# Start-up of the fused block: the full-height spread of c, filler matmuls that keep the PE clock up, and the constant set-up that goes with them

A Trainium2 kernel in raw Bass, reviewed for correctness before it was run.

## The reference

~~~python
import math
import jax, jax.numpy as jnp
from jax import lax
import numpy as np
D_MODEL = 2048
BATCH = 1
SEQ = 512
DEPTH = 1
HEAD_DIM = 128
MIX_WIDTH = D_MODEL
N_RET_HEADS = MIX_WIDTH // HEAD_DIM // 2
N_DIFF_HEADS = MIX_WIDTH // HEAD_DIM // 2
RET_DK = HEAD_DIM
RET_DV = HEAD_DIM
RET_WIDTH = N_RET_HEADS * RET_DV
DIFF_DQK = HEAD_DIM // 2
DIFF_DV = HEAD_DIM
DIFF_WIDTH = N_DIFF_HEADS * DIFF_DV
D_FF = 4 * D_MODEL
RET_CHUNK = 128
Q_BLOCK = 128
ROPE_THETA = 500000.0
RET_THETA = 10000.0
DIFF_ROT_DIM = DIFF_DQK // 4
NORM_EPS = 1e-6
GN_EPS = 1e-5
IN_SPLITS = (RET_WIDTH, RET_WIDTH, RET_WIDTH, RET_WIDTH,
             N_DIFF_HEADS * 2 * DIFF_DQK, N_DIFF_HEADS * 2 * DIFF_DQK, DIFF_WIDTH)
IN_WIDTH = sum(IN_SPLITS)
kernel_name = "hybrid_retention_diffattn_block"
def lambda_init(layer_idx):
    return 0.8 - 0.6 * math.exp(-0.3 * layer_idx)
def rms_norm(x, w, eps=NORM_EPS):
    xf = x.astype(jnp.float32)
    y = xf * lax.rsqrt(jnp.mean(xf * xf, axis=-1, keepdims=True) + eps)
    return (y * w.astype(jnp.float32)).astype(x.dtype)
def modulate(h, shift, scale):
    return h * (1.0 + scale[:, None, :]) + shift[:, None, :]
def rotary(x, rot_dim, base):
    T = x.shape[-2]
    pos = jnp.arange(T, dtype=jnp.float32)
    inv = base ** (-jnp.arange(0, rot_dim, 2, dtype=jnp.float32) / rot_dim)
    ang = pos[:, None] * inv[None, :]
    cos = jnp.cos(ang).astype(x.dtype)
    sin = jnp.sin(ang).astype(x.dtype)
    half = rot_dim // 2
    x1 = x[..., :half]
    x2 = x[..., half:rot_dim]
    return jnp.concatenate([x1 * cos - x2 * sin, x2 * cos + x1 * sin, x[..., rot_dim:]], axis=-1)
def retention_chunkwise(q, k, v, log_gamma):
    B, H, T, dk = q.shape
    dv = v.shape[-1]
    C = RET_CHUNK
    NC = T // C
    idx = jnp.arange(C, dtype=jnp.float32)
    rel = idx[:, None] - idx[None, :]
    lg = log_gamma[:, None, None]
    decay = jnp.where(rel[None] >= 0, jnp.exp(jnp.maximum(rel, 0.0)[None] * lg), 0.0)
    xi = jnp.exp((idx + 1.0)[None, :] * log_gamma[:, None])
    zeta = jnp.exp((C - 1.0 - idx)[None, :] * log_gamma[:, None])
    chunk_decay = jnp.exp(C * log_gamma)
    def to_chunks(t):
        return t.reshape(B, H, NC, C, t.shape[-1]).transpose(2, 0, 1, 3, 4)
    def step(S, inp):
        qc, kc, vc = inp
        inner = jnp.einsum('bhid,bhjd->bhij', qc, kc) * decay[None]
        o = jnp.einsum('bhij,bhjv->bhiv', inner, vc)
        o = o + jnp.einsum('bhid,bhdv->bhiv', qc, S) * xi[None, :, :, None]
        S = S * chunk_decay[None, :, None, None] + jnp.einsum(
            'bhjd,bhjv->bhdv', kc * zeta[None, :, :, None], vc)
        return S, o
    S0 = jnp.zeros((B, H, dk, dv), jnp.float32)
    _, o = lax.scan(step, S0, (to_chunks(q), to_chunks(k), to_chunks(v)))
    return o.transpose(1, 2, 0, 3, 4).reshape(B, H, T, dv)
def diff_attention(q, k, v, lam):
    T = q.shape[3]
    nb = T // Q_BLOCK
    scale = DIFF_DQK ** -0.5
    kpos = jnp.arange(T)
    def block(i):
        qb = lax.dynamic_slice_in_dim(q, i * Q_BLOCK, Q_BLOCK, axis=3)
        s = jnp.einsum('bhcqd,bhckd->bhcqk', qb, k) * scale
        qpos = i * Q_BLOCK + jnp.arange(Q_BLOCK)
        mask = kpos[None, :] <= qpos[:, None]
        s = jnp.where(mask, s, -jnp.inf)
        p = jax.nn.softmax(s, axis=-1)
        a = p[:, :, 0] - lam * p[:, :, 1]
        return jnp.einsum('bhqk,bhkd->bhqd', a, v)
    o = lax.map(block, jnp.arange(nb))
    B, H = q.shape[0], q.shape[1]
    return o.transpose(1, 2, 0, 3, 4).reshape(B, H, T, v.shape[-1])
def setup_inputs(seed: int = 0) -> dict:
    key = jax.random.key(seed)
    ks = jax.random.split(key, 18)
    f32 = jnp.float32
    x = jax.random.normal(ks[0], (BATCH, SEQ, D_MODEL), f32)
    c = jax.random.normal(ks[1], (BATCH, D_MODEL), f32)
    w_ada = jax.random.normal(ks[2], (DEPTH, D_MODEL, 6 * D_MODEL), f32) * (0.5 * D_MODEL ** -0.5)
    b_ada = jax.random.normal(ks[3], (DEPTH, 6 * D_MODEL), f32) * 0.02
    norm1_w = 1.0 + 0.05 * jax.random.normal(ks[4], (DEPTH, D_MODEL), f32)
    norm2_w = 1.0 + 0.05 * jax.random.normal(ks[5], (DEPTH, D_MODEL), f32)
    w_in = jax.random.normal(ks[6], (DEPTH, D_MODEL, IN_WIDTH), f32) * D_MODEL ** -0.5
    ret_gn_w = 1.0 + 0.05 * jax.random.normal(ks[7], (DEPTH, RET_WIDTH), f32)
    diff_lq1 = 0.1 * jax.random.normal(ks[8], (DEPTH, DIFF_DQK), f32)
    diff_lk1 = 0.1 * jax.random.normal(ks[9], (DEPTH, DIFF_DQK), f32)
    diff_lq2 = 0.1 * jax.random.normal(ks[10], (DEPTH, DIFF_DQK), f32)
    diff_lk2 = 0.1 * jax.random.normal(ks[11], (DEPTH, DIFF_DQK), f32)
    diff_subln_w = 1.0 + 0.05 * jax.random.normal(ks[12], (DEPTH, DIFF_WIDTH), f32)
    w_out = jax.random.normal(ks[13], (DEPTH, MIX_WIDTH, D_MODEL), f32) * MIX_WIDTH ** -0.5
    w_mlp1 = jax.random.normal(ks[14], (DEPTH, D_MODEL, D_FF), f32) * D_MODEL ** -0.5
    w_mlp2 = jax.random.normal(ks[15], (DEPTH, D_FF, D_MODEL), f32) * D_FF ** -0.5
    final_norm_w = 1.0 + 0.05 * jax.random.normal(ks[16], (D_MODEL,), f32)
    return {"x": x, "c": c, "w_ada": w_ada, "b_ada": b_ada, "norm1_w": norm1_w,
            "norm2_w": norm2_w, "w_in": w_in, "ret_gn_w": ret_gn_w,
            "diff_lq1": diff_lq1, "diff_lk1": diff_lk1, "diff_lq2": diff_lq2,
            "diff_lk2": diff_lk2, "diff_subln_w": diff_subln_w, "w_out": w_out,
            "w_mlp1": w_mlp1, "w_mlp2": w_mlp2, "final_norm_w": final_norm_w}
def reference(x, c, w_ada, b_ada, norm1_w, norm2_w, w_in, ret_gn_w, diff_lq1, diff_lk1,
              diff_lq2, diff_lk2, diff_subln_w, w_out, w_mlp1, w_mlp2, final_norm_w):
    B, T, _ = x.shape
    f32 = jnp.float32
    log_gamma = jnp.log(1.0 - 2.0 ** (-5.0 - jnp.arange(N_RET_HEADS, dtype=f32)))
    split_pts = list(np.cumsum(IN_SPLITS)[:-1])
    silu_c = jax.nn.silu(c)
    for l in range(DEPTH):
        mod = silu_c @ w_ada[l] + b_ada[l]
        sh1, sc1, g1, sh2, sc2, g2 = jnp.split(mod, 6, axis=-1)
        h = modulate(rms_norm(x, norm1_w[l]), sh1, sc1)
        proj = h @ w_in[l]
        rq, rk, rv, rg, dq, dk, dv = jnp.split(proj, split_pts, axis=-1)
        def heads(t, d):
            return t.reshape(B, T, -1, d).transpose(0, 2, 1, 3).astype(f32)
        rq_h = rotary(heads(rq, RET_DK), RET_DK, RET_THETA)
        rk_h = rotary(heads(rk, RET_DK), RET_DK, RET_THETA) * (RET_DK ** -0.5)
        rv_h = heads(rv, RET_DV)
        y_ret = retention_chunkwise(rq_h, rk_h, rv_h, log_gamma)
        mu = jnp.mean(y_ret, axis=-1, keepdims=True)
        var = jnp.mean(jnp.square(y_ret - mu), axis=-1, keepdims=True)
        y_ret = (y_ret - mu) * lax.rsqrt(var + GN_EPS)
        y_ret = y_ret.transpose(0, 2, 1, 3).reshape(B, T, RET_WIDTH) * ret_gn_w[l].astype(f32)
        y_ret = y_ret * jax.nn.silu(rg.astype(f32))
        dq_h = dq.reshape(B, T, N_DIFF_HEADS, 2, DIFF_DQK).transpose(0, 2, 3, 1, 4).astype(f32)
        dk_h = dk.reshape(B, T, N_DIFF_HEADS, 2, DIFF_DQK).transpose(0, 2, 3, 1, 4).astype(f32)
        dq_h = rotary(dq_h, DIFF_ROT_DIM, ROPE_THETA)
        dk_h = rotary(dk_h, DIFF_ROT_DIM, ROPE_THETA)
        dv_h = heads(dv, DIFF_DV)
        lam_init = lambda_init(l)
        lam = (jnp.exp(jnp.sum(diff_lq1[l].astype(f32) * diff_lk1[l].astype(f32)))
               - jnp.exp(jnp.sum(diff_lq2[l].astype(f32) * diff_lk2[l].astype(f32)))
               + lam_init)
        y_dif = diff_attention(dq_h, dk_h, dv_h, lam)
        y_dif = y_dif * lax.rsqrt(jnp.mean(y_dif * y_dif, axis=-1, keepdims=True) + GN_EPS)
        y_dif = y_dif.transpose(0, 2, 1, 3).reshape(B, T, DIFF_WIDTH)
        y_dif = y_dif * diff_subln_w[l].astype(f32) * (1.0 - lam_init)
        mixed = jnp.concatenate([y_ret, y_dif], axis=-1).astype(x.dtype) @ w_out[l]
        x = x + g1[:, None, :] * mixed
        h2 = modulate(rms_norm(x, norm2_w[l]), sh2, sc2)
        mlp = jnp.square(jax.nn.relu(h2 @ w_mlp1[l])) @ w_mlp2[l]
        x = x + g2[:, None, :] * mlp
    return rms_norm(x, final_norm_w)
_drawn_inputs = setup_inputs
def setup_inputs(seed=0):
    import zlib
    import numpy as np
    out = dict(_drawn_inputs(seed))
    spreads = {}
    factors = {'norm1_w': 3.733,
     'ret_gn_w': 8.0,
     'diff_lq1': 5.977,
     'diff_lk1': 64.0,
     'diff_lq2': 64.0,
     'diff_subln_w': 32.2,
     'norm2_w': 8.0,
     'diff_lk2': 8.0}
    for name, (base, spread) in spreads.items():
        noise = np.random.default_rng([zlib.crc32(name.encode()), seed]).standard_normal(out[name].shape)
        drawn = base * np.exp(spread * noise) if base else spread * noise
        out[name] = __import__('jax').numpy.asarray(drawn.astype(out[name].dtype))
    for name, factor in factors.items():
        out[name] = (out[name] * factor).astype(out[name].dtype)
    return out
~~~

## The kernel before

This version passed the check below.

Parts that the change does not touch are left out, as marked.

~~~python
from contextlib import ExitStack
import numpy as np
import concourse.bass as bass
from concourse import mybir
F32 = mybir.dt.float32
F32R = mybir.dt.float32r
BF16 = mybir.dt.bfloat16
ALU = mybir.AluOpType
ACT = mybir.ActivationFunctionType
AX_X = mybir.AxisListType.X
P128 = 128
D = 2048
TOK = 512
KT = D // P128
TB = TOK // P128
HD = 128
NRET = 8
NDIF = 8
DQK = HD // 2
FF = 4 * D
HALF = D // 2
NORM_EPS = 1e-6
GN_EPS = 1e-5
LAM_INIT = 0.8 - 0.6
QK_SCALE = float(DQK) ** -0.5
SQUARE_TOP = 1.8446e19
MEAN_TOP = 2.658e36
FLOOR = -3.0e38
SPARE_OUT, SPARE_UP = 4, 6
LN_SCALE = 2.0 ** -64
SILU_SET, LN_EXP_SET = 18, 6
BLOCKS = 8
CHUNK = BLOCKS * P128
NRAW = 4
NW = 2
NADA = 2
NADA_1 = 4
MLP_GROUPS = FF // P128 // BLOCKS
EARLY = 4
FIRST = KT
C_DIF = FIRST + 6 * EARLY + 8 * (NRET - 1 - EARLY)
C_OUT = C_DIF + 6 * NDIF
C_MLP = C_OUT + 2 * KT
PER_GROUP = 4 * BLOCKS
N_CHUNKS = C_MLP + PER_GROUP * MLP_GROUPS
A_RET = 2 * KT
NORM_BLOCKS = ((0, 1, 2, 3), (0, 1), (2, 3), (0, 1), (2, 3))
OWN_SQUARES = (0, 6)
PE_SQUARES = (8, 10, 12)
ADDED_SQUARES = tuple(m for m in range(1, KT) if m not in PE_SQUARES)
FIRST_SUMS = len(ADDED_SQUARES) + 1
NORM_SQUARES = (FIRST_SUMS, FIRST_SUMS + KT - 1, FIRST_SUMS + KT - 1)
TAIL_SUMS, TAIL_SQUARES = FIRST_SUMS + KT - 1, KT + 1
# ... lines 54 to 71 left out
ADA_LAST = (0, 1, 1, 2, 0, 0)
COLS_6, COLS_8, COLS_LAST = sum(ADA_6), sum(ADA_8), sum(ADA_LAST)
C_LOOP = EARLY * COLS_6
C_LAST = C_LOOP + (NRET - 1 - EARLY) * COLS_8
C_GATE2 = C_LAST + COLS_LAST
assert C_GATE2 == 3 * KT
WHOLE = (1, 3, 4, 6, 7, 9, 11, 12, 14)
SPLIT = tuple(k for k in range(KT) if k not in WHOLE)
Y_SPLITS = ((2, 3, 4), (5, 6, 7), (8, 9), (10, 11, 12), (13, 14), (), (15,))
STRIP = [0, 512, 896, 1152]
STRIPS = 1280
ROWS = [0, 128, 384, 768]
V_B1, V_B, V_N1, V_N2, V_FIN, V_HEAD = 0, 32, 96, 112, 128, 144
N_VEC = 160
# ... lines 86 to 117 left out
def block_kernel(nc, x_t, c, ada, weights, vecs, lams, rot, decay, ident_in, mask_in, out):
    with ExitStack() as ctx:
        def sb(name, shape, dt=F32):
            return ctx.enter_context(nc.sbuf_tensor(name, shape, dt))
        def sem(name):
            return ctx.enter_context(nc.semaphore(name))
# ... lines 124 to 128 left out
        act_lo = act_lo_at.enter_context(nc.sbuf_tensor("act_lo", [P128, KT, TOK], F32R))
# ... lines 130 to 150 left out
        def in_turn(*groups):
            made = []
            for i, group in enumerate(groups):
                stack = ctx if i == len(groups) - 1 else ExitStack()
                made += [stack.enter_context(nc.sbuf_tensor(name, shape, dt)) for name, shape, dt in group]
                if stack is not ctx:
                    stack.close()
            return made
# ... lines 159 to 171 left out
        def sbh(name, shape, dt=F32):
            return heads.enter_context(nc.sbuf_tensor(name, shape, dt))
        ada_sb = sbh("ada_sb", [P128, NADA, D])
        silu_c = sbh("silu_c", [P128, D])
        rot_sb = sbh("rot_sb", [P128, 2, TOK])
        decay_sb = sbh("decay_sb", [P128, TOK])
# ... lines 178 to 182 left out
        ada_3 = ada_3_at.enter_context(nc.sbuf_tensor("ada_3", [P128, D], F32))
# ... lines 184 to 203 left out
        lam_sum = sbh("lam_sum", [P128, 2])
        lam_exp = sbh("lam_exp", [P128, 2])
        scores_seen = sbh("scores_seen", [P128, 1])
        heads.close()
        u_hi = sb("u_hi", [P128, BLOCKS, TOK], F32R)
        u_lo = sb("u_lo", [P128, BLOCKS, TOK], F32R)
        relu = sb("relu", [P128, 2, TOK])
        usq = sb("usq", [P128, 2, TOK])
        bank = [ctx.enter_context(nc.psum_tensor(f"bank{i}", [P128, TOK], F32)) for i in range(8)]
        ps_a, ps_b, ps_c, ps_d = bank[4:8]
        c_landed, vec_landed = sem("c_landed"), sem("vec_landed")
        lam_landed, ident_landed, mask_landed = sem("lam_landed"), sem("ident_landed"), sem("mask_landed")
        rot_landed, decay_landed = sem("rot_landed"), sem("decay_landed")
        raw_landed = [sem(f"raw_landed{i}") for i in range(NRAW)]
        ada_landed = [sem(f"ada_landed{i}") for i in range(NADA_1)]
        half_landed = [sem(f"half_landed{i}") for i in range(4)]
        x_landed = [sem(f"x_landed{i}") for i in range(KT // 2)]
        hi_ready, lo_ready, chunk_done = sem("hi_ready"), sem("lo_ready"), sem("chunk_done")
        const_ready, setup_ready = sem("const_ready"), sem("setup_ready")
        c_spread, silu_ready = sem("c_spread"), sem("silu_ready")
        half_dotted, dot_done = sem("half_dotted"), sem("dot_done")
        first_sq, own_sq = sem("first_sq"), sem("own_sq")
        scale_ready, modr_ready = sem("scale_ready"), sem("modr_ready")
        first_done = sem("first_done")
        lam_dotted, lam_exped, lam_ready = sem("lam_dotted"), sem("lam_exped"), sem("lam_ready")
        sq_ready, ssq_ready = sem("sq_ready"), sem("ssq_ready")
        mean_done, tok_v_ready, tok_r_ready = sem("mean_done"), sem("tok_v_ready"), sem("tok_r_ready")
        spread_done, r_all_ready = sem("spread_done"), sem("r_all_ready")
        hf_ready, h_ready = sem("hf_ready"), sem("h_ready")
        act_hi_ready, act_ready = sem("act_hi_ready"), sem("act_ready")
        q_read, k_read, q_ready, k_ready = sem("q_read"), sem("k_read"), sem("q_ready"), sem("k_ready")
        v_ready, gate_ready, y_ret_ready = sem("v_ready"), sem("gate_ready"), sem("y_ret_ready")
        v_summed, v_mean_ready = sem("v_summed"), sem("v_mean_ready")
        scores_done, scores2_done, strips_ready = sem("scores_done"), sem("scores2_done"), sem("strips_ready")
        v_turned, v_tok_ready = sem("v_turned"), sem("v_tok_ready")
        o_done, o_ready = sem("o_done"), sem("o_ready")
        sq_head_ready, var_done, ve_ready = sem("sq_head_ready"), sem("var_done"), sem("ve_ready")
        ln_ready, rs0_ready, rs_ready = sem("ln_ready"), sem("rs0_ready"), sem("rs_ready")
        newton, half_ready, turned = sem("newton"), sem("half_ready"), sem("turned")
        rotated_hi, rotated = sem("rotated_hi"), sem("rotated")
        wide_read = sem("wide_read")
        sq_lo_ready = sem("sq_lo_ready")
        y_part_ready, y_dif_ready, root_gated = sem("y_part_ready"), sem("y_dif_ready"), sem("root_gated")
# ... lines 247 to 260 left out
        def _(sp):
# ... lines 262 to 276 left out
            def load_ada_half(i):
                to = ada_at(i // 2)[:, i % 2 * HALF:(i % 2 + 1) * HALF]
                sp.dma_start(to, ada[i]).then_inc(half_landed[i], 16)
            def load_phase(h, s0, slots):
# ... lines 281 to 289 left out
            for p in range(KT // 2):
                sp.dma_start(xy[:, 2 * p:2 * p + 2], x_t[:, 2 * p:2 * p + 2]).then_inc(x_landed[p], 16)
            for k in range(KT):
                if k == 0:
# ... lines 294 to 299 left out
                if k == 1:
                    sp.dma_start(lam_in, lams.partition_broadcast(P128)).then_inc(lam_landed, 16)
                    sp.dma_start(mask_f, mask_in).then_inc(mask_landed, 16)
            load_raw(Count(FIRST))
# ... lines 304 to 318 left out
            for s in range(C_OUT, C_MLP):
                if C_OUT + 4 <= s < C_OUT + 12:
                    p = s - C_OUT - 4
                    sp.wait_ge(act_ready, KT + 2 * p + 2)
                    sp.dma_start(xy[:, 2 * p:2 * p + 2], x_t[:, 2 * p:2 * p + 2]).then_inc(x_landed[p], 16)
                load_raw(Count(s))
                m = (s - C_OUT - 4) // 2
# ... lines 326 to 331 left out
            for part in range(2):
                for half in range(2):
                    cols = slice(half * HALF, (half + 1) * HALF)
                    for tb, scaled in ((2 * part, scaled_v), (2 * part + 1, scaled_s)):
                        sp.wait_ge(scaled, 2 * part + half + 1)
# ... lines 337 to 339 left out
        def _(pe):
            def split_products(pairs, s, done=chunk_done):
                w = w_place(s)
                pe.wait_ge(hi_ready, made(s))
                for i, acc, hi, lo, first, _, ready in pairs:
                    if ready is not None:
                        pe.wait_ge(*ready)
                    stationary = w_hi[:, w, i * P128:(i + 1) * P128]
# ... lines 348 to 350 left out
                for i, acc, hi, _, _, last, _ in pairs:
                    mm = pe.matmul(acc, w_lo[:, w, i * P128:(i + 1) * P128], hi, start=False, stop=last)
                if done is not None:
                    mm.then_inc(done, 1)
            def tile_chunk(s, b, half):
# ... lines 356 to 358 left out
            def first_chunk(k):
                w = w_place(Count(k))
                def product(i, weight, moving, start=False, stop=False):
                    return pe.matmul(bank[i][:], weight[:, w, i * P128:(i + 1) * P128], moving[:, k], start=start, stop=stop)
                pe.wait_ge(hi_ready, made(Count(k)))
                pe.wait_ge(act_hi_ready, k + 1)
                for i in range(BLOCKS):
                    if k == 0 and bank[i] is ps_b:
                        pe.wait_ge(r_all_ready, 1)
                    product(i, w_hi, act_hi, start=k == 0)
                pe.wait_ge(act_ready, SPLIT.index(k) + 1)
                if k < KT - 1:
                    for i in range(BLOCKS):
                        product(i, w_hi, act_lo)
                    pe.wait_ge(lo_ready, made(Count(k)))
                    for i in range(BLOCKS):
                        mm = product(i, w_lo, act_hi)
                    mm.then_inc(chunk_done, 1)
                else:
                    pe.wait_ge(lo_ready, made(Count(k)))
                    for i in range(BLOCKS):
                        product(i, w_hi, act_lo)
                        product(i, w_lo, act_hi, stop=True).then_inc(*((first_done, 1) if i < BLOCKS - 1 else (chunk_done, 1)))
            def spread_c():
                pe.wait_ge(c_landed, 16)
                for i in range(4):
                    pe.matmul(bank[i][:], ones[0:1], silu_c[0:1, i * TOK:(i + 1) * TOK], start=True, stop=True)\
                        .then_inc(c_spread, 1)
            def first_sums():
                for n, m in enumerate(PE_SQUARES + (None,)):
                    if m is None:
                        pe.wait_ge(ssq_ready, FIRST_SUMS)
                    else:
                        pe.wait_ge(first_sq, first_squares(m))
                    for tb in range(TB):
                        tokens = slice(tb * P128, (tb + 1) * P128)
                        mm = pe.matmul(ps_a[:, tb:tb + 1], ssq[:, tokens] if m is None else square_at(m)[:, tokens], inv_d[:],
                                       start=n == 0 and tb == 0, stop=m is None, skip_group_check=True)
                mm.then_inc(mean_done, 1)
            def whole_chunk(k):
                pe.wait_ge(raw_landed[k % NRAW], 16 * (k // NRAW + 1))
                pe.wait_ge(h_ready, WHOLE.index(k) + 1)
                for i in range(BLOCKS):
                    mm = pe.matmul(bank[i][:], raw[:, k % NRAW, i * P128:(i + 1) * P128], xy[:, k],
                                   start=k == 0, stop=k == KT - 1)
                mm.then_inc(chunk_done, 1)
            def quad_chunk(s, j, ready0):
                split_products([(i, bank[i % 4][:], act_hi[:, 2 * j + i // 4], act_lo[:, 2 * j + i // 4],
                                 j == 0 and i < 4, j == 7 and i >= 4,
                                 (act_ready, ready0 + 2 * j + i // 4 + 1) if i % 4 == 0 else None)
                                for i in range(BLOCKS)], s)
            def tile_part(s, b, half, part, done, between=None, at=BLOCKS):
                cols = half_tokens(part)
                def pairs(blocks):
                    return [(i, bank[b][:, cols], act_hi[:, 8 * half + i, cols], act_lo[:, 8 * half + i, cols],
                             half == 0 and i == 0, half == 1 and i == BLOCKS - 1, None) for i in blocks]
                w = w_place(s)
                pe.wait_ge(hi_ready, made(s))
                for i, acc, hi, lo, first, _, _ in pairs(range(BLOCKS)):
                    if i == at:
# ... lines 419 to 421 left out
                    pe.matmul(acc, stationary, lo, start=False, stop=False)
                if between is not None and at == BLOCKS:
                    between()
                pe.wait_ge(lo_ready, made(s))
                for i, acc, hi, _, _, last, _ in pairs(range(BLOCKS)):
                    mm = pe.matmul(acc, w_lo[:, w, i * P128:(i + 1) * P128], hi, start=False, stop=last)
                if done is not None:
                    mm.then_inc(done, 1)
            def quad_part(s, j, part, between, done, early=None):
# ... lines 431 to 433 left out
                for k in (2 * j, 2 * j + 1):
                    if early is not None and k % 2 == 1:
                        early()
                    pe.wait_ge(act_hi_half_ready if part == 0 else act_hi_ready, hi_count + k + 1)
                    for moving, ready, count in ((act_hi, None, 0),
                                                 (act_lo, act_half_ready if part == 0 else act_ready, lo_count + k + 1)):
                        if ready is not None:
                            pe.wait_ge(ready, count)
                        for t in range(4):
                            i = 4 * (k % 2) + t
                            pe.matmul(bank[t][:, cols], w_hi[:, w, i * P128:(i + 1) * P128], moving[:, k, cols],
                                      start=part == 0 and k == 0 and ready is None, stop=False)
                if between is not None:
                    between()
                pe.wait_ge(lo_ready, made(s))
                for k in (2 * j, 2 * j + 1):
                    for t in range(4):
                        i = 4 * (k % 2) + t
                        mm = pe.matmul(bank[t][:, cols], w_lo[:, w, i * P128:(i + 1) * P128], act_hi[:, k, cols],
                                       start=False, stop=False)
                if done is not None:
                    mm.then_inc(done, 1)
            def token_sums(n):
# ... lines 457 to 461 left out
                if n > 1:
                    pe.wait_ge(sq_ready, KT + n - 2)
                    for tb in blocks:
                        mm = pe.matmul(ps_a[:, tb:tb + 1], square_at(2 * KT - 1)[:, tb * P128:(tb + 1) * P128], inv_d[:],
                                       start=False, stop=True, skip_group_check=True)
                mm.then_inc(mean_done, 1)
            def token_spread(n):
                pe.wait_ge(tok_r_ready, n)
                for tb in NORM_BLOCKS[n - 1]:
                    mm = pe.matmul(ps_b[:, tb * P128:(tb + 1) * P128], tok_r[:, tb:tb + 1].broadcast_to([P128, P128]),
                                   ident, start=True, stop=True)
                mm.then_inc(spread_done, 1)
            def exact_product(acc, stationary, moving, start=True, stop=True):
                pe.matmul(acc, stationary[0], moving[0], start=start, stop=False)
                pe.matmul(acc, stationary[0], moving[1], start=False, stop=False)
                return pe.matmul(acc, stationary[1], moving[0], start=False, stop=stop)
            def ret_scores(hp):
                pe.wait_ge(q_ready, hp + 1)
# ... lines 480 to 519 left out
            def head_out(hp):
                pe.wait_ge(strips_ready, hp + 1)
                pe.wait_ge(v_tok_ready, hp + 1)
                for jb in range(TB):
                    mm = pe.matmul(ps_a[:, jb * P128:], v_tok[:, jb], strips[:, STRIP[jb]:STRIP[jb] + TOK - jb * P128],
                                   start=(jb == 0), stop=(jb == TB - 1), skip_group_check=True)
                mm.then_inc(o_done, 1)
            def head_var(hp):
                pe.wait_ge(sq_lo_ready, hp + 1)
                pe.matmul(ps_c[:], inv_hd[:], sq_hi, start=True, stop=False)
                pe.matmul(ps_c[:], inv_hd[:], sq_lo, start=False, stop=True).then_inc(var_done, 1)
            def turn_dif_v(hp):
                pe.wait_ge(prob_ready, hp - NRET + 1)
# ... lines 533 to 538 left out
                split_products([(i, bank[0][:], act_hi[:, 8 * half + i], act_lo[:, 8 * half + i],
                                 half == 0 and i == 0, half == 1 and i == BLOCKS - 1, low_half(8 * half + i))
                                for i in range(BLOCKS)], s)
            def project(h, s0, slots, stage):
                head1 = isinstance(h, int) and h == 1
                for j in range(slots):
                    at = j - 1 if head1 else j
                    late = stage is ret_stage and (at == 0 or at == 4 and not head1)
                    if at in stage and not late:
                        stage[at](h - 1)
                    if j % 2 == 0:
                        pe.wait_ge((q_read, k_read, v_ready, gate_ready)[j // 2], h)
                    if head1 and j < 2:
                        first_tile_chunk(s0 + j, j)
                    else:
                        tile_chunk(s0 + j, j // 2, j % 2)
                    if late:
                        if head1 and at == 0:
                            pe.wait_ge(gate_ready, 1 + EARLY)
                        stage[at](h - 1)
            pe.wait_ge(const_ready, 2)
            spread_c()
            first_sums()
            pe.wait_ge(const_ready, 4)
            token_spread(1)
            pe.wait_ge(silu_ready, 4)
            for k in range(KT):
                if k in WHOLE:
                    whole_chunk(k)
                else:
                    first_chunk(k)
            pe.wait_ge(setup_ready, 2)
            for h in range(1, EARLY + 1):
                project(h, Count(FIRST + 6 * (h - 1)), 6, ret_stage)
            with pe.Fori(EARLY + 1, NRET) as h:
                project(h, Count(C_DIF - 8 * NRET, (8, h)), 8, ret_stage)
            project(NRET, Count(C_DIF), 6, ret_stage)
            project(NRET + 1, Count(C_DIF + 6), 6, dif_stage)
            with pe.Fori(0, 3) as i:
                for e in range(2):
                    project(2 * i + (NRET + 2 + e), Count(C_DIF + 12 + 6 * e, (12, i)), 6, dif_stage)
            for j in range(8):
                if j in dif_stage:
                    dif_stage[j](NRET + NDIF - 1)
                if j == 0:
                    for s, n in ((q_read, 16), (k_read, 16), (v_ready, 16), (gate_ready, NRET)):
                        pe.wait_ge(s, n)
# ... lines 586 to 686 left out
        def _(act):
# ... lines 688 to 698 left out
            def modulated_hi(n, k):
# ... lines 700 to 703 left out
                if n == 0 and k in WHOLE:
                    nc.scalar.activation(xy[:, k], hf[:, k % 2], ACT.Identity, bias=shift).then_inc(h_ready, 1)
                nc.scalar.activation(act_hi[:, k], hf[:, k % 2], ACT.Identity, bias=shift).then_inc(act_hi_ready, 1)
            def modulated_hi_part(k, part):
# ... lines 708 to 711 left out
            def square_part(part):
# ... lines 713 to 715 left out
                act.wait_ge(ssq_ready, square_sums(m) - 1)
                nc.scalar.activation(sq[:, m % 2, cols], xy[:, KT - 1, cols], ACT.Square).then_inc(sq_ready, 1)
            def first_square(m):
                act.wait_ge(x_landed[m // 2], 16)
                nc.scalar.activation(square_at(m), xy[:, m], ACT.Square).then_inc(first_sq, 1)
            def scale1(k):
                act.wait_ge(dot_done, 2 * k + 1)
# ... lines 723 to 725 left out
            def square_x(m, x_wait):
                act.wait_ge(*x_wait)
                if m % KT >= 2:
                    act.wait_ge(ssq_ready, square_sums(m) - 1)
                nc.scalar.activation(square_at(m), xy[:, m % KT], ACT.Square).then_inc(sq_ready, 1)
            def take_gate(h, source, done, count):
                act.wait_ge(done, count)
                to = xy[:, NRET + h] if isinstance(h, int) else xy[:, bass.ds(h + NRET, 1)].squeeze(1)
                nc.scalar.activation(to, source[:], ACT.Silu).then_inc(gate_ready, 1)
            def take_v(h, s_end):
# ... lines 736 to 794 left out
            ret_stage = {1: centre_v, 2: take_o}
            dif_stage = {0: softmax1, 1: softmax2, 2: take_v_tok, 4: square_o, 5: rough_root}
            def head(h, s0, slots, stage):
                for j in range(slots):
                    head1 = isinstance(h, int) and h == 1
                    at = j - 1 if head1 else j
                    if not (head1 and j == 0):
                        round_w(s0 + (j + 1))
                    if j == 0:
                        take_v(h - 1, s0)
                    if at in stage:
                        stage[at](h - 1)
                    if j == 5 and stage is ret_stage:
                        rough_root(h - 1)
                    if j == 2:
                        round_rotated(2 * h + 1, q_hi)
                    if j == 4:
                        round_rotated(2 * h + 2, k_hi)
                if slots == 8:
                    take_gate(h, bank[3], chunk_done, (s0 + 8).value())
                    load_table(LN_EXP_SET)
            act.dma_start(silu_c[0:1], c.partition_broadcast(1)).then_inc(c_landed, 16)
            act.dma_start(vec[:], vecs).then_inc(vec_landed, 16)
            act.dma_start(ident_early, ident_in).then_inc(ident_landed, 16)
            load_table(SILU_SET)
            for m in range(KT):
                if m not in OWN_SQUARES:
                    first_square(m)
                if m % 2 == 1 and m < 8:
                    i = m // 2
                    act.wait_ge(c_spread, i + 1)
                    nc.scalar.activation(silu_c[:, i * TOK:(i + 1) * TOK], bank[i][:], ACT.Silu).then_inc(silu_ready, 1)
            act.wait_ge(vec_landed, 16)
            scale1(0)
            round_w(Count(0))
            for k in range(KT):
                modulated_hi(0, k)
                if k == 0:
                    spread(1)
                if k + 1 < KT:
                    scale1(k + 1)
                if k + 1 in SPLIT:
                    round_w(Count(k + 1))
                if k == 9:
                    act.wait_ge(lam_dotted, 1)
                    nc.scalar.activation(lam_exp[:], lam_sum[:], ACT.Exp).then_inc(lam_exped, 1)
# ... lines 841 to 859 left out
            def split_y(k):
                if k < NRET:
                    act.wait_ge(y_ret_ready, k + 1)
                else:
                    act.wait_ge(y_dif_ready, k - NRET + 1)
                nc.scalar.activation(act_hi[:, k], xy[:, k], ACT.Copy).then_inc(act_hi_ready, 1)
            act.wait_ge(chunk_done, C_OUT - 1)
            split_y(0)
# ... lines 868 to 905 left out
            def take_u(g, i, t, s_end, spare=None):
                n = 8 * g + i
                act.wait_ge(chunk_done, s_end.value())
                if not isinstance(n, int) or n >= 2:
                    act.wait_ge(u_ready, n - 1)
                nc.scalar.activation(relu[:, t % 2], bank[t if spare is None else spare][:], ACT.Relu).then_inc(relu_ready, 1)
                act.wait_ge(relu_ready, n + 1)
                nc.scalar.activation(u_hi[:, i], relu[:, t % 2], ACT.Square).then_inc(u_hi_ready, 1)
# ... lines 914 to 934 left out
            def last_part(m, part, n):
                cols = half_tokens(part)
                act.wait_ge(x_part_ready, n)
                act.wait_ge(ssq_ready, square_sums(2 * KT + m) - 1)
                nc.scalar.activation(sq[:, m % 2, cols], xy[:, m, cols], ACT.Square).then_inc(sq_ready, 1)
                act.wait_ge(z_turned, m - 1)
                nc.scalar.activation(hf[:, m % 2, cols], xy[:, m, cols], ACT.Copy,
# ... lines 942 to 964 left out
        def _(dve):
# ... lines 966 to 1007 left out
            def whole_rest(k):
                dve.wait_ge(h_ready, WHOLE.index(k) + 1)
                dve.wait_ge(act_hi_ready, k + 1)
                nc.vector.tensor_tensor(act_lo[:, k], xy[:, k], act_hi[:, k].bitcast(F32), ALU.subtract).then_inc(act_ready, 1)
            def normed_part(k, part):
                cols = half_tokens(part)
# ... lines 1014 to 1037 left out
            def first_square_sums():
                dve.wait_ge(x_landed[0], 16)
                nc.vector.tensor_tensor(ssq, xy[:, 0], xy[:, 0], ALU.mult).then_inc(ssq_ready, 1)
                for n, m in enumerate(ADDED_SQUARES):
                    if m + 1 in OWN_SQUARES:
                        dve.wait_ge(x_landed[(m + 1) // 2], 16)
                        nc.vector.tensor_tensor(square_at(m + 1), xy[:, m + 1], xy[:, m + 1], ALU.mult).then_inc(own_sq, 1)
                    dve.wait_ge(*((own_sq, 1) if m in OWN_SQUARES else (first_sq, first_squares(m))))
                    dve.wait_ge(ssq_ready, n + 1)
                    nc.vector.tensor_tensor(ssq, ssq, square_at(m), ALU.add).then_inc(ssq_ready, 1)
# ... lines 1048 to 1124 left out
            def row_tops(hp, blocks, scores, found, ready):
                dve.wait_ge(scores, hp + 1 if scores is scores_done else hp - NRET + 1)
                nc.vector.memset(scores_seen[:], 1.0)
                dve.wait_ge(setup_ready, 2)
# ... lines 1129 to 1161 left out
            def modulation_rest(a, part, summed):
                if summed is not None:
                    dve.wait_ge(modr_ready, summed)
                dot_ada(a, partr[:, part:part + 1])
# ... lines 1166 to 1197 left out
            def head_dif(h, s0):
                for j in range(6):
                    if j == 0:
                        tops1(h - 1)
                    if j == 1:
                        tops2(h - 1)
                    if j == 3:
                        diff_strips(h - 1)
                    rest_w(s0 + (j + 1))
                    if j == 3 and not (isinstance(h, int) and h == NRET + 1):
                        finish_dif(h - 2)
                    if j == 1:
                        factors(h - 1)
                        if isinstance(h, int) and h == NRET + 1:
                            finish_ret(h - 2)
                    if j == 2:
                        combine(h - 1)
                        rotate_q(h, s0 + 2, True)
                    if j == 4:
                        clamp_o(h - 1)
                        rotate_k(h, s0 + 4, True)
                    if j == 5:
                        var_eps(h - 1)
            nc.vector.memset(ones[:], 1.0).then_inc(const_ready, 1)
            nc.vector.memset(inv_d[:], 1.0 / D).then_inc(const_ready, 1)
            dve.wait_ge(const_ready, 1)
            nc.vector.tensor_scalar(inv_hd[:], ones[:], 1.0 / HD, None, ALU.mult).then_inc(const_ready, 1)
            first_square_sums()
            dve.wait_ge(ident_landed, 16)
            nc.vector.tensor_copy(ident_r[:], ident_early).then_inc(const_ready, 1)
            dve.wait_ge(vec_landed, 16)
            dve.wait_ge(silu_ready, 2)
            half_dot(0, 0)
            token_mean(1)
            dve.wait_ge(silu_ready, 4)
            half_dot(0, 1)
            half_dot(1, 0)
            half_dot(1, 1)
            for k in range(KT):
                normed(0, k)
                if k == 0:
                    rest_w(Count(0))
                    modulated_rest(0, 0)
                if k + 1 < KT:
                    dot1(k + 1, 0)
                if k in SPLIT and k > 0:
# ... lines 1244 to 1274 left out
            with dve.Fori(EARLY + 1, NRET) as h:
                head_ret(h, Count(C_DIF - 8 * NRET, (8, h)), ADA_8)
            head_ret(NRET, Count(C_DIF), ADA_LAST, dif=True)
            dve.wait_ge(modr_ready, NRET)
            nc.vector.scalar_tensor_tensor(amul[:, 1], modr[:, 2], 1.0, vec[:, V_N2:V_N2 + KT], ALU.add, ALU.mult)\
# ... lines 1280 to 1284 left out
            def split_y(k):
                dve.wait_ge(act_hi_ready, KT + k + 1)
                nc.vector.tensor_tensor(act_lo[:, k], xy[:, k], act_hi[:, k].bitcast(F32), ALU.subtract).then_inc(act_ready, 1)
            split_y(0)
            split_y(1)
# ... lines 1290 to 1322 left out
            def residual_out(m, s_end):
                dve.wait_ge(x_landed[m // 2], 32)
                residual(0, m, m % 4, s_end, SPARE_OUT if m == 4 else None)
            for m in range(4):
# ... lines 1327 to 1346 left out
            rest_w(Count(C_MLP - 1))
            dve.wait_ge(x_landed[KT // 2 - 1], 32)
            residual_part(0)
            token_mean(2)
# ... lines 1351 to 1409 left out
            def residual_last(m, part, b, done, count):
                cols = half_tokens(part)
                dve.wait_ge(done, count)
                nc.vector.scalar_tensor_tensor(xy[:, m, cols], bank[b][:, cols], modr[:, 3, m:m + 1], xy[:, m, cols],
                                               ALU.mult, ALU.add).then_inc(x_part_ready, 1)
            def take_part(m, part, n):
# ... lines 1416 to 1429 left out
            def scale_row(tb, half):
                dve.wait_ge(tok_r_ready, 4 + tb // 2)
                dve.wait_ge(tile_ready, KT + 2 * (tb // 2))
                row = rows_out[:, tb, half * HALF:(half + 1) * HALF]
                nc.vector.tensor_scalar(row, row, tok_r[:, tb:tb + 1], None, ALU.mult).then_inc(scaled_v, 1)
            for m in range(KT - 2):
# ... lines 1436 to 1453 left out
            take_part(KT - 2, 1, KT + 1)
            last_mean(1)
            take_part(KT - 1, 1, KT + 2)
            scale_row(2, 0)
            scale_row(2, 1)
        @block.gpsimd
        def _(pool):
            def token_root(n):
                pool.wait_ge(tok_v_ready, n)
                cols = norm_columns(n)
                nc.gpsimd.tensor_tensor(tok_r[:, cols], tok_v[:, cols], minus_half[:, cols], ALU.pow).then_inc(tok_r_ready, 1)
            def rest_rotated(n, to_hi, to_lo, ready):
                pool.wait_ge(rotated_hi, n)
                nc.gpsimd.tensor_tensor(to_lo[:], rot_a, to_hi[:].bitcast(F32), ALU.subtract).then_inc(ready, 1)
            def rest_q(h):
                rest_rotated(2 * h + 1, q_hi, q_lo, q_ready)
            def rest_k(h):
                rest_rotated(2 * h + 2, k_hi, k_lo, k_ready)
            def square_rest(hp):
                pool.wait_ge(sq_head_ready, hp + 1)
                nc.gpsimd.tensor_tensor(sq_lo, sq_head, sq_hi.bitcast(F32), ALU.subtract).then_inc(sq_lo_ready, 1)
            nc.gpsimd.memset(ln_shift[:], 0.5 * float(np.log(LN_SCALE))).then_inc(half_ready, 1)
            nc.gpsimd.memset(minus_half[:], -0.5).then_inc(half_ready, 1)
            pool.wait_ge(half_ready, 2)
            token_root(1)
            rest_q(0)
            rest_k(0)
            for h in range(1, NRET + 1):
                rest_q(h)
                square_rest(h - 1)
                rest_k(h)
            for h in range(NRET + 1, NRET + NDIF):
                rest_q(h)
                square_rest(h - 1)
                rest_k(h)
            square_rest(NRET + NDIF - 1)
            token_root(2)
            token_root(3)
            token_root(4)
            token_root(5)
def blocks_of(w):
    k, m = w.shape
    return w.reshape(k // P128, P128, m // P128, P128).transpose(0, 2, 1, 3)
def tile_chunks(blocks, ms):
    n_k = blocks.shape[0]
    b = blocks[:, ms].reshape(n_k // BLOCKS, BLOCKS, len(ms), P128, P128)
    return b.transpose(2, 0, 3, 1, 4).reshape(-1, P128, CHUNK)
# ... lines 1501 to 1517 left out
def ada_rows(w_ada):
    cols = w_ada.T.reshape(6, KT, P128, 2, HALF).transpose(0, 1, 3, 2, 4)
    first = np.stack([cols[1], cols[0]], axis=1).reshape(-1, P128, HALF)
    rest = np.stack([cols[2], cols[3], cols[4], cols[5]]).reshape(-1, P128, HALF)
    return np.concatenate([first, rest])
def columns(v):
# ... lines 1524 to 1530 left out
def rotary_tables():
# ... lines 1532 to 1536 left out
    out[0, 0] = np.tile(np.cos(ang), (2, 1))
# ... lines 1538 to 1542 left out
    for at in (0, DQK):
        out[1, 0, at:at + rot_dim] = np.tile(np.cos(ang), (2, 1))
# ... lines 1545 to 1551 left out
def kernel(x, c, w_ada, b_ada, norm1_w, norm2_w, w_in, ret_gn_w, diff_lq1, diff_lk1, diff_lq2, diff_lk2,
# ... lines 1553 to 1570 left out
    aps = [nc.dram_tensor(name, a.shape, mybir.dt.from_np(a.dtype), kind="ExternalInput").ap()
           for name, a in arrays.items()]
    out = nc.dram_tensor("out", (TOK, D), F32, kind="ExternalOutput").ap()
# ... lines 1574 to 1577 left out
~~~

## The change

The change keeps TensorE busy from the first microseconds, so that its clock has been raised by the time the first projection runs. It makes the spread of `c` a full 128-row matmul over a zeroed `silu_c` whose row 0 holds `c`, and it puts throw-away matmuls into bank 6 between the short set-up products. VectorE and GpSimd each clear half of `silu_c`, and ScalarE issues the load of `c` once both halves are clear. The count on `const_ready` that guards the identity rises from 4 to 5 to make room for the new memset.

~~~diff
--- before.py
+++ after.py
@@ -221,9 +221,9 @@
         hi_ready, lo_ready, chunk_done = sem("hi_ready"), sem("lo_ready"), sem("chunk_done")
         const_ready, setup_ready = sem("const_ready"), sem("setup_ready")
         c_spread, silu_ready = sem("c_spread"), sem("silu_ready")
         half_dotted, dot_done = sem("half_dotted"), sem("dot_done")
-        first_sq, own_sq = sem("first_sq"), sem("own_sq")
+        first_sq, own_sq, c_cleared = sem("first_sq"), sem("own_sq"), sem("c_cleared")
         scale_ready, modr_ready = sem("scale_ready"), sem("modr_ready")
         first_done = sem("first_done")
         lam_dotted, lam_exped, lam_ready = sem("lam_dotted"), sem("lam_exped"), sem("lam_ready")
         sq_ready, ssq_ready = sem("sq_ready"), sem("ssq_ready")
@@ -381,10 +381,13 @@
                         product(i, w_lo, act_hi, stop=True).then_inc(*((first_done, 1) if i < BLOCKS - 1 else (chunk_done, 1)))
             def spread_c():
                 pe.wait_ge(c_landed, 16)
                 for i in range(4):
-                    pe.matmul(bank[i][:], ones[0:1], silu_c[0:1, i * TOK:(i + 1) * TOK], start=True, stop=True)\
+                    pe.matmul(bank[i][:], ones[:], silu_c[:, i * TOK:(i + 1) * TOK], start=True, stop=True)\
                         .then_inc(c_spread, 1)
+            def keep_warm(moving, n):
+                for _ in range(n):
+                    pe.matmul(bank[6][:, 0:moving.shape[-1]], ones[:], moving, start=True, stop=True)
             def first_sums():
                 for n, m in enumerate(PE_SQUARES + (None,)):
                     if m is None:
                         pe.wait_ge(ssq_ready, FIRST_SUMS)
@@ -393,8 +396,10 @@
                     for tb in range(TB):
                         tokens = slice(tb * P128, (tb + 1) * P128)
                         mm = pe.matmul(ps_a[:, tb:tb + 1], ssq[:, tokens] if m is None else square_at(m)[:, tokens], inv_d[:],
                                        start=n == 0 and tb == 0, stop=m is None, skip_group_check=True)
+                    if m is not None:
+                        keep_warm(xy[:, 0], 1)
                 mm.then_inc(mean_done, 1)
             def whole_chunk(k):
                 pe.wait_ge(raw_landed[k % NRAW], 16 * (k // NRAW + 1))
                 pe.wait_ge(h_ready, WHOLE.index(k) + 1)
@@ -556,12 +561,16 @@
                         if head1 and at == 0:
                             pe.wait_ge(gate_ready, 1 + EARLY)
                         stage[at](h - 1)
             pe.wait_ge(const_ready, 2)
+            keep_warm(ones[:], 8)
             spread_c()
+            pe.wait_ge(x_landed[0], 16)
             first_sums()
-            pe.wait_ge(const_ready, 4)
+            keep_warm(xy[:, 0], 1)
+            pe.wait_ge(const_ready, 5)
             token_spread(1)
+            keep_warm(xy[:, 0], 2)
             pe.wait_ge(silu_ready, 4)
             for k in range(KT):
                 if k in WHOLE:
                     whole_chunk(k)
@@ -812,11 +821,13 @@
                         round_rotated(2 * h + 2, k_hi)
                 if slots == 8:
                     take_gate(h, bank[3], chunk_done, (s0 + 8).value())
                     load_table(LN_EXP_SET)
-            act.dma_start(silu_c[0:1], c.partition_broadcast(1)).then_inc(c_landed, 16)
             act.dma_start(vec[:], vecs).then_inc(vec_landed, 16)
             act.dma_start(ident_early, ident_in).then_inc(ident_landed, 16)
+            act.wait_ge(const_ready, 2)
+            act.wait_ge(c_cleared, 1)
+            act.dma_start(silu_c[0:1], c.partition_broadcast(1)).then_inc(c_landed, 16)
             load_table(SILU_SET)
             for m in range(KT):
                 if m not in OWN_SQUARES:
                     first_square(m)
@@ -1218,8 +1229,9 @@
                         rotate_k(h, s0 + 4, True)
                     if j == 5:
                         var_eps(h - 1)
             nc.vector.memset(ones[:], 1.0).then_inc(const_ready, 1)
+            nc.vector.memset(silu_c[:, 0:HALF], 0.0).then_inc(const_ready, 1)
             nc.vector.memset(inv_d[:], 1.0 / D).then_inc(const_ready, 1)
             dve.wait_ge(const_ready, 1)
             nc.vector.tensor_scalar(inv_hd[:], ones[:], 1.0 / HD, None, ALU.mult).then_inc(const_ready, 1)
             first_square_sums()
@@ -1471,8 +1483,9 @@
                 rest_rotated(2 * h + 2, k_hi, k_lo, k_ready)
             def square_rest(hp):
                 pool.wait_ge(sq_head_ready, hp + 1)
                 nc.gpsimd.tensor_tensor(sq_lo, sq_head, sq_hi.bitcast(F32), ALU.subtract).then_inc(sq_lo_ready, 1)
+            nc.gpsimd.memset(silu_c[:, HALF:], 0.0).then_inc(c_cleared, 1)
             nc.gpsimd.memset(ln_shift[:], 0.5 * float(np.log(LN_SCALE))).then_inc(half_ready, 1)
             nc.gpsimd.memset(minus_half[:], -0.5).then_inc(half_ready, 1)
             pool.wait_ge(half_ready, 2)
             token_root(1)
~~~

## The check

The check is the build for the chip, then a run in the instruction-level simulator with its race detector on. The run must end, and the outputs must be finite and agree with the reference within bounds. The ways it can end:

A. it passes
B. a data race: two accesses to the same memory (SBUF, PSUM or DRAM) that nothing orders, a PSUM bank conflict among them
C. a semaphore race: a wait that different increments can meet, or an increment or clear that is not ordered with a wait and can change what the wait sees
D. deadlock or hang: instructions wait on each other for ever, whether the build finds the cycle, the simulator stops, or the run times out
E. NaN or inf turns up in an output or on the way
F. wrong values: finite, but they differ from the reference by more than the check allows
G. a read of memory that was never written or still holds another tile's data, or an access out of bounds
H. the build refuses the kernel: no space, an operand or instruction that the hardware rules do not allow, or a check of the builder such as low-precision accumulation
I. the chip stops the program with an error

## The review, before the run

**`silu_c`.** There are three writers before PE reads it: the VectorE memset of `[:, 0:HALF]`, the GpSimd memset of `[:, HALF:]`, and the DMA into row 0.
- ScalarE issues the DMA only after `act.wait_ge(const_ready, 2)` and `act.wait_ge(c_cleared, 1)`, so both memsets come before it.
- PE waits `c_landed` 16, which carries that order on to `spread_c`.
- The later Silu writes wait `c_spread` i+1, and matmul i reads only its own 512 columns.
- Every row is written, so no NaN enters. The sum is c plus 127 zeros, which leaves the value unchanged.

**Bank 6.** Only PE writes it in the start-up code shown. Its next use is `first_chunk(0)` with `start=True` on the same engine. `ps_a` (4) and `ps_b` (5) are other banks. Each filler fits one bank (128 or 512 fp32 columns) and closes its own group.

**`xy[:, 0]` as filler operand.** PE waits `x_landed[0]` 16 first. Column 0 is not in `WHOLE`, so `modulated_hi` does not overwrite it in this phase. Later writes of y come behind `chunk_done`. `xy` and `ones` are both used as plain fp32.

**Progress.** The two memsets wait on nothing, so ScalarE's new waits are met. ScalarE's `c_spread` waits need PE, which needs only `const_ready` and `c_landed`. No cycle appears.

**`const_ready`, counted.** All increments shown come from VectorE, in program order.

| count | before | after |
|---|---|---|
| 1 | `ones` | `ones` |
| 2 | `inv_d` | `silu_c[:, 0:HALF]` |
| 3 | `inv_hd` | `inv_d` |
| 4 | `ident_r` | `inv_hd` |
| 5 | – | `ident_r` |

The wait before `token_spread(1)` became 5, which is right. VectorE's own wait for 1 still means `ones`. PE's opening `pe.wait_ge(const_ready, 2)` did not change. It used to cover `ones` and `inv_d`; it now covers `ones` and half of `silu_c`.

**`inv_d`, the place that deserves the least trust.** It is written by `nc.vector.memset(inv_d[:], 1.0 / D)`, which raises the count to 3. It is read by PE in `first_sums` as the moving operand for m = 8, 10 and 12, then for `ssq`. PE's waits before the m = 8 read are:
- `const_ready` 2: stops one VectorE instruction short of `inv_d`.
- `c_landed` 16: the DMA was issued by ScalarE behind `const_ready` 2 and GpSimd's `c_cleared`. Neither includes the `inv_d` memset.
- `x_landed[0]` 16: an SP load, with no visible VectorE dependency.
- `first_sq` at `first_squares(8)`: raised by ScalarE's `first_square`, whose own wait is `x_landed[m // 2]`. The loop's other wait is `c_spread`, which comes from PE itself.

VectorE's own square of block 6 uses `own_sq`, which PE does not wait on here. The first edge that carries the memset of `inv_d` to PE is `pe.wait_ge(ssq_ready, FIRST_SUMS)`, and that belongs to the last group (`m is None`). `const_ready` 5 comes later still. So the twelve matmuls for m = 8, 10 and 12 read `inv_d` with nothing ordering them after its write.

In time the memset should finish long before x blocks 8 and 9 land and are squared. The simulated values should therefore be right, and an uninitialised read is unlikely. A detector that follows semaphore order would still report the pair. It could escape only if ScalarE's wait is credited with a count of 3 already reached, or if an unseen line adds an edge.

**Other checks.** Shapes and halves agree (`HALF` = 1024). `first_sums` still attaches `mean_done` to its own last matmul, because the filler result is not bound to `mm` and the last pass adds no filler. GpSimd's extra memset has its own semaphore, so `half_ready` is unaffected.

Chances: A 13%, B 78%, C 2%, D 1%, E 1%, F 1%, G 2%, H 2%, I 0%.

Forecast: B

## The result

The version failed with a data race.

~~~text
RaceCondition: Single-core race (core 0)
READ(inv_d) without proper synchronization with prior op WRITE(inv_d) which is DVE instruction #3, but this READ is only synchronized with DVE instructions through #2.
Prior Instruction I-7420 : DVE Memset out=[dt.float32@inv_d_set:[[1, 128], [1, 1]]] mode=Const constant=973078528  update:S[const_ready]++1
Current Instruction I-684 :  PE Matmult wait:S[first_sq]>=7 out=[dt.float32@bank4_set:[[512, 128], [1, 1]]] in=[dt.float32@inv_d_set:[[1, 128], [1, 1]], dt.float32@rows_out_set+4096:[[8192, 128], [1, 128]]] start_tensor_calc=True stop_tensor_calc=False tile_size=(128, 128) tile_position=(0, 0) 
~~~

## The repair

A later version passed the same check. Against the failing version:

~~~diff
--- before.py
+++ after.py
@@ -818,19 +818,19 @@
                     if j == 2:
                         round_rotated(2 * h + 1, q_hi)
                     if j == 4:
                         round_rotated(2 * h + 2, k_hi)
                 if slots == 8:
                     take_gate(h, bank[3], chunk_done, (s0 + 8).value())
                     load_table(LN_EXP_SET)
             act.dma_start(vec[:], vecs).then_inc(vec_landed, 16)
             act.dma_start(ident_early, ident_in).then_inc(ident_landed, 16)
-            act.wait_ge(const_ready, 2)
+            act.wait_ge(const_ready, 3)
             act.wait_ge(c_cleared, 1)
             act.dma_start(silu_c[0:1], c.partition_broadcast(1)).then_inc(c_landed, 16)
             load_table(SILU_SET)
             for m in range(KT):
                 if m not in OWN_SQUARES:
                     first_square(m)
                 if m % 2 == 1 and m < 8:
                     i = m // 2
                     act.wait_ge(c_spread, i + 1)
@@ -1224,20 +1224,20 @@
                     if j == 2:
                         combine(h - 1)
                         rotate_q(h, s0 + 2, True)
                     if j == 4:
                         clamp_o(h - 1)
                         rotate_k(h, s0 + 4, True)
                     if j == 5:
                         var_eps(h - 1)
             nc.vector.memset(ones[:], 1.0).then_inc(const_ready, 1)
+            nc.vector.memset(inv_d[:], 1.0 / D).then_inc(const_ready, 1)
             nc.vector.memset(silu_c[:, 0:HALF], 0.0).then_inc(const_ready, 1)
-            nc.vector.memset(inv_d[:], 1.0 / D).then_inc(const_ready, 1)
             dve.wait_ge(const_ready, 1)
             nc.vector.tensor_scalar(inv_hd[:], ones[:], 1.0 / HD, None, ALU.mult).then_inc(const_ready, 1)
             first_square_sums()
             dve.wait_ge(ident_landed, 16)
             nc.vector.tensor_copy(ident_r[:], ident_early).then_inc(const_ready, 1)
             dve.wait_ge(vec_landed, 16)
             dve.wait_ge(silu_ready, 2)
             half_dot(0, 0)
             token_mean(1)
~~~

## Which parts matter

Each of these was run through the same check:

- only the part of the repair at lines 827 to 827 (from `act.wait_ge(const_ready, 2)`) of the failing version: passed the check
- only the part of the repair at lines 1233 to 1234 (from `nc.vector.memset(silu_c[:, 0:HALF], 0.0).then_inc(const_ready, 1)`) of the failing version: failed with a data race ("RaceCondition: Single-core race (core 0) / WRITE(silu_c) without proper synchronization with prior op WRITE(silu_c) which is DVE instruction #3, but this WRITE is only synchronized with DVE instructions through #2. The current op is SDMA packets on HWDGE queue of Activation (qActDynamicHW) engines 0 (#2 on engine 0). / Prior Instruction I-7420 : DVE Memset out=[dt.float32@silu_c_set:[[2048, 128], [1, 1024]]] mode=Const constant=0  update:S[const_ready]++1")

## Why

**The cause.** The change put a new VectorE memset between two old ones:

`nc.vector.memset(ones[:], 1.0).then_inc(const_ready, 1)`
`nc.vector.memset(silu_c[:, 0:HALF], 0.0).then_inc(const_ready, 1)`
`nc.vector.memset(inv_d[:], 1.0 / D).then_inc(const_ready, 1)`

These are the first three VectorE instructions, so `inv_d` became instruction #3 and raises `const_ready` to 3. TensorE still opens with `pe.wait_ge(const_ready, 2)`. Before the change, a count of 2 meant `ones` and `inv_d`. After it, 2 means `ones` and half of `silu_c`. The later wait was renumbered from 4 to 5, but this one kept its old number.

**How the message arises.** The prior instruction is a memset with constant 973078528. That is 0x3A000000, the fp32 pattern of 2^-11, or 1/2048 = `1.0 / D`. The current instruction is a matmul into `bank4` with `wait:S[first_sq]>=7` and `start_tensor_calc=True`.

ScalarE squares every m except 0 and 6, so m = 1, 2, 3, 4, 5, 7, 8 make seven squares. The matmul is therefore the first one of `first_sums`, at m = 8 and tb = 0, where `start=n == 0 and tb == 0` holds.

At that point TensorE knows of VectorE only through these edges:

- its own wait for `const_ready` 2;
- `c_landed`, whose DMA ScalarE issued after `act.wait_ge(const_ready, 2)`;
- `first_sq`, raised by ScalarE after that same wait.

All three stop at instruction #2, as the tool says. The first edge that reaches #3 is `pe.wait_ge(ssq_ready, FIRST_SUMS)`, which stands only before the last group. By the code, all twelve matmuls for m = 8, 10 and 12 are exposed. The tool reports only the first.

**The repair.** The runs of its parts decide this.

- `act.wait_ge(const_ready, 3)` alone passed. With the failing order of memsets, 3 includes `inv_d`. ScalarE then issues the load of `c` after it. TensorE reaches `first_sums` only after `pe.wait_ge(c_landed, 16)`, and the `first_sq` increments follow the same ScalarE wait. The order is real, so this cures the fault and does not merely quiet the checker.
- Swapping the two memsets alone failed with another race. The swap makes TensorE's wait for 2 cover `inv_d` again, but moves the clearing of `silu_c` to #3. ScalarE's wait for 2 then no longer covers that memset, and the DMA into `silu_c[0:1]` races it: "this WRITE is only synchronized with DVE instructions through #2".

The swap is therefore not needed for the check. In the full repair it gives TensorE's wait its old meaning back, and the raised ScalarE wait is then what protects `silu_c`. Raising TensorE's opening wait to 3 in the failing order should also give a direct edge; not run.

**What has nothing to do with it.** Neither the fillers of `keep_warm`, the added `x_landed[0]` wait, `const_ready` 5 nor the GpSimd memset with `c_cleared` is touched by the repair.

**Not settled.** The failing run gives no output values, so whether the simulated sums would have been right is unknown. The runs also do not show which of the two paths through ScalarE the detector used in the passing run.

## On a chip

The missing order is real on a chip, because the Trainium skill (the architecture big-picture page) says the engines run in parallel and synchronize only through semaphores; an early read would put stale bytes into the token means. By the code, harm is unlikely in time: the one-column memset directly follows the one TensorE waited for, while the matmul also needs the load of `c`, x block 8 and seven squares. No chip run is shown.

## The review in hindsight

The review was right, and named both the place and the mechanism. The deciding step was the before-and-after table of `const_ready`, followed by the question of what the unchanged `pe.wait_ge(const_ready, 2)` now covers: "It used to cover `ones` and `inv_d`; it now covers `ones` and half of `silu_c`."

It then closed the indirect routes one at a time (`c_landed`, `x_landed[0]`, `first_sq`) and found that none went past VectorE's second instruction. That step matters: the passing run of the ScalarE line alone shows that an indirect route would have been enough.

It also separated timing from order, expecting right values and still forecasting the race. No real flaw appears in the steps that decided the forecast.

## What to carry to other kernels

When an increment is inserted into a counted semaphore, rewrite the table of what each count means and recheck every wait on it, including those the diff does not touch. Then follow the indirect edges too, since another engine's wait or a DMA's completion may carry the missing order or stop at the same count. Reordering producers changes what the counts between them cover: here, by the code, the swap alone makes a count of 2 cover `inv_d` for TensorE again, and its run showed that it exposed another writer.
